# A change to a kernel

A Trainium2 kernel in raw Bass. Each change is traced through the code before it is run; then its result is given, and at the end why.

## The inputs

From the reference program:

~~~python
D_MODEL = 1024
BATCH = 1
SEQ = 1024
DEPTH = 1
DEC_BATCH = 1
DEC_SEQ = 64
PAST_LEN = 256
CHUNK = 64
MIX_WIDTH = D_MODEL
RWKV_WIDTH = MIX_WIDTH // 2
RWKV_HEAD = 64
RWKV_HEADS = RWKV_WIDTH // RWKV_HEAD
DECAY_LORA = 32
AAA_LORA = 32
GATE_LORA = 64
GLA_WIDTH = MIX_WIDTH - RWKV_WIDTH
GLA_HEADS = 4
GLA_DV = GLA_WIDTH // GLA_HEADS
GLA_DK = GLA_DV // 2
GLA_KEY_WIDTH = GLA_HEADS * GLA_DK
GLA_GATE_RANK = 16
GLA_TAU = 16.0
RWKV_PROJ = 3 * RWKV_WIDTH + DECAY_LORA + AAA_LORA + GATE_LORA
GLA_PROJ = 2 * GLA_KEY_WIDTH + GLA_WIDTH + GLA_GATE_RANK + GLA_WIDTH
IN_PROJ = RWKV_PROJ + GLA_PROJ
N_GROUPS = 4
EXPERTS_PER_GROUP = 4
N_EXPERTS = N_GROUPS * EXPERTS_PER_GROUP
TOP_K = 2
D_EXPERT = 512
RMS_EPS = 1e-6
LNX_EPS = 64e-5
kernel_name = "rwkv7_gla_hier_moe_streaming_step"
~~~

The reference program's inputs, by name, type and shape:

~~~text
x_prompt: float32 [1, 1024, 1024]
x_sample: float32 [1, 64, 1024]
c_prompt: float32 [1, 1024]
c_sample: float32 [1, 1024]
state_rwkv_shift: float32 [1, 1, 1664]
state_rwkv_wkv: float32 [1, 1, 8, 64, 64]
state_gla_kv: float32 [1, 1, 4, 64, 128]
w_ada: float32 [1, 1024, 6144]
b_ada: float32 [1, 6144]
norm1_g: float32 [1, 1024]
norm2_g: float32 [1, 1024]
w_in: float32 [1, 1024, 3216]
mu_shift: float32 [1, 1664]
w0: float32 [1, 512]
w_decay_up: float32 [1, 32, 512]
a0: float32 [1, 512]
w_a_up: float32 [1, 32, 512]
w_g_up: float32 [1, 64, 512]
k_k: float32 [1, 512]
k_a: float32 [1, 512]
r_k: float32 [1, 8, 64]
lnx_w: float32 [1, 512]
lnx_b: float32 [1, 512]
w_gla_gate_up: float32 [1, 16, 256]
b_gla_gate: float32 [1, 256]
gla_norm_g: float32 [1, 512]
w_out: float32 [1, 1024, 1024]
w_router_group: float32 [1, 1024, 4]
b_router_group: float32 [1, 4]
w_router_expert: float32 [1, 1024, 16]
b_router_expert: float32 [1, 16]
w_expert_gate: float32 [1, 16, 1024, 512]
w_expert_up: float32 [1, 16, 1024, 512]
w_expert_down: float32 [1, 16, 512, 1024]
w_ada_final: float32 [1024, 2048]
b_ada_final: float32 [2048]
normf_g: float32 [1024]
~~~

## The kernel

This version passes the check below. Parts that the changes do not touch are left out, as marked.

~~~python
from contextlib import ExitStack
import concourse.bass as bass
from concourse import mybir
F32 = mybir.dt.float32
I32 = mybir.dt.int32
U32 = mybir.dt.uint32
ALU = mybir.AluOpType
ACT = mybir.ActivationFunctionType
AX_X = mybir.AxisListType.X
P = 128
D = 1024
KT = D // P
SEQ = 1024
DEC = 64
T = SEQ + DEC
NP = SEQ // P
NT = NP + 1
RW = 512
NJ = RW // P
# ... lines 20 to 30 left out
    at, places = 0, []
# ... lines 32 to 59 left out
def build(nc, a, o, debug=None):
    ctx = ExitStack()
    with ctx:
        def sem(name):
            return nc.alloc_semaphore(name=name)
        def sb(name, shape, dt=F32):
            return ctx.enter_context(nc.sbuf_tensor(name, shape, dt))
# ... lines 67 to 74 stand in the diff
            "h2": dram("moe_input", (T, D)),
            "y": dram("expert_rows", (NTILE * P, D)),
        }
        banks = ctx.enter_context(nc.psum_tensor("banks", [P, 8 * 512], F32))
        psum = [banks[:, 512 * i:512 * i + 512] for i in range(8)]
        c = {
            "ident": sb("ident", [P, P]), "ones": sb("ones", [P, P]), "headones": sb("headones", [P, P]),
            "after": sb("after", [P, P]),
# ... lines 83 to 95 left out
            "block_expert": sb("block_expert", [1, NBO + 1], I32),
# ... lines 97 to 102 stand in the diff
            with nc.sbuf_tensor("xT", [P, KT, T], F32) as xT:
                c["xT"] = xT
                modulation_block(nc, a, d, c, psum)
                projection_block(nc, a, d, c, banks)
            recurrence_block(nc, a, o, d, c, psum)
        with nc.sbuf_tensor("final_rows", [P, 2, 3, D], F32) as final_rows:
            experts_block(nc, a, d, c, psum, final_rows)
# ... lines 110 to 115 stand in the diff
    for _ in range(count):
        pe.matmul(bank[:, 0:P], ident[:, :], ident[:, :], start=True, stop=True)
def over4(mask):
    return mask.unsqueeze(1).to_broadcast([mask.shape[0], 4, mask.shape[1]])
def need(eng, sem, value):
    if not isinstance(value, int) or value > 0:
        eng.wait_ge(sem, value)
def reg(eng, value):
    return value if isinstance(value, int) else eng.to_reg(value)
def modulation_block(nc, a, d, c, psum):
    with nc.cleanup_on_exit(), ExitStack() as ctx:
        def sem(name):
            return nc.alloc_semaphore(name=name)
        def sb(name, shape, dt=F32):
            return ctx.enter_context(nc.sbuf_tensor(name, shape, dt))
# ... lines 131 to 184 left out
        block = ctx.enter_context(nc.Block())
# ... lines 186 to 199 left out
        def _(pool):
# ... lines 201 to 211 left out
            nc.gpsimd.affine_select(out=c["ident"][:, :], in_=c["ones"][:, :], pattern=[[1, P]], compare_op=ALU.is_equal,
                                    fill=0.0, base=0, channel_multiplier=-1).then_inc(ident_made, 1)
            nc.gpsimd.affine_select(out=c["after"][:, :], in_=c["ones"][:, :], pattern=[[1, P]], compare_op=ALU.is_gt,
                                    fill=0.0, base=0, channel_multiplier=-1).then_inc(ident_made, 1)
            nc.gpsimd.affine_select(out=c["upto"][:, :], in_=c["ones"][:, :], pattern=[[1, P]], compare_op=ALU.is_ge,
                                    fill=0.0, base=0, channel_multiplier=-1).then_inc(ident_made, 1)
# ... lines 218 to 357 left out
def projection_block(nc, a, d, c, banks):
    with nc.cleanup_on_exit(), ExitStack() as ctx:
        sems = {}
        def sg(name):
            if name not in sems:
                sems[name] = nc.alloc_semaphore(name=name)
            return sems[name]
        def sb(name, shape, dt=F32):
            return ctx.enter_context(nc.sbuf_tensor(name, shape, dt))
# ... lines 367 to 369 left out
        up = sb("up", [P, P])
# ... lines 371 to 379 left out
        lora = sb("lora", [P, T])
# ... lines 381 to 383 left out
        out = {n: sb("out_" + n, [P, T]) for n in "ABKRWG"}
# ... lines 385 to 390 stand in the diff
        X2 = slice(SEQ, T)
        mod_bank = banks[:, 6 * 512:6 * 512 + P]
# ... lines 393 to 403 left out
        block = ctx.enter_context(nc.Block())
# ... lines 405 to 412 left out
        def of_bank(first, i, rows=P):
            three = banks[0:rows, 512 * first:512 * first + 1536].rearrange("p (c t) -> p c t", c=3)
            return three[:, 0:2, 0:352] if i == 0 else three[:, 2, 0:T - 704]
        def of_row(buf, i, rows=slice(0, P), at=0):
# ... lines 417 to 500 left out
        def _(pool):
# ... lines 502 to 504 left out
                nc.gpsimd.memset(raw[n][:, 0:1], 0.0).then_inc(sg("reset_filled"), 1)
# ... lines 506 to 511 stand in the diff
            def mod_store(j, u):
                *_, at = mod_piece(j, u)
                need(pool, sg("ada_added"), 3 * j + u + 1)
                for r in range(4):
                    pool.dma_start(d["mod"][:, bass.ds(at + P * r, P)], mod[32 * r:32 * r + 2, :]).then_inc(sg("ada_stored"), 16)
            def features(j):
# ... lines 518 to 526 left out
                for n, f in (("W", F_WG), ("G", F_BG), ("A", F_A), ("B", F_B), ("K", F_K), ("R", F_R)):
                    store(n, f + j, out[n], j + 1)
# ... lines 529 to 535 stand in the diff
            store("W", F_SG, out["W"], NJ + 1)
            store("A", F_GV + 2, out["A"], NJ + 2)
            store("G", F_SG + 1, out["G"], NJ + 1)
# ... lines 539 to 544 stand in the diff
        @block.tensor
        def _(pe):
# ... lines 547 to 551 left out
            def raise_rank(dst, lo_row, hi_row, src):
                for i, (lo, hi) in enumerate(CHUNKS):
                    mm = pe.matmul(out_of(dst, i), up[lo_row:hi_row, :], src[lo_row:hi_row, lo:hi], start=True, stop=True)
                return mm
            def head_sums(dst, src):
# ... lines 557 to 571 stand in the diff
                    if i == 0:
# ... lines 573 to 578 stand in the diff
                project(A, W["k"]).then_inc(sg("k_done"), 1)
                if j:
                    mod_turn(j - 1, 2)
                need(pe, sg("w_loaded_r"), 16 * (j + 1))
# ... lines 583 to 595 stand in the diff
                need(pe, sg("a_read"), j + 1)
                need(pe, sg("k_squared"), j + 1)
                head_sums(B, t2).then_inc(sg("norm_done"), 1)
                mod_turn(j, 1)
                need(pe, sg("v_read"), 2 * j + 2)
                raise_rank(A, 64, 128, lora).then_inc(sg("g_done"), 1)
                need(pe, sg("norm_read"), j + 1)
                need(pe, sg("rk_made"), j + 1)
                head_sums(B, t1).then_inc(sg("bonus_done"), 1)
# ... lines 605 to 621 left out
            for i, (lo, hi) in enumerate(CHUNKS):
                for s in range(2):
                    for r in range(4):
                        mm = pe.matmul(banks[32 * r:32 * r + 32, 512 * (A + i):512 * (A + i) + hi - lo], W["k"][:, 2 * r + s, 0:32],
                                       hT[:, 2 * r + s, lo:hi], start=s == 0, stop=s == 1)
            mm.then_inc(sg("k_done"), 1)
            mod_turn(NJ - 1, 2)
# ... lines 629 to 634 stand in the diff
            gla("ga0", A, ("made_A", NJ + 1))
            gla("gb0", B, ("made_B", NJ + 1))
            gla("va1", A, ("made_W", NJ + 1))
# ... lines 638 to 645 left out
        def _(act):
# ... lines 647 to 651 left out
            def unpack(n, src, read):
                third = banks[:, 512 * (src + 2):512 * (src + 2) + T - 704]
                nc.scalar.copy(raw[n][:, 1:705].rearrange("p (c t) -> p c t", c=2), of_bank(src, 0))
                nc.scalar.copy(raw[n][:, 705:SEQ + 1], third[:, 0:SEQ - 704]).then_inc(read, 1)
                nc.scalar.copy(raw[n][:, SEQ + 2:], third[:, SEQ - 704:]).then_inc(read, 1)
            def take(n, src, done, index):
                need(act, sg(n + "_mixed"), done * 2)
                unpack(n, src, sg(n + "_read"))
                nc.scalar.copy(raw[n][:, SEQ + 1:SEQ + 2], sh[:, index]).then_inc(sg(n + "_before"), 1)
# ... lines 661 to 664 left out
            unpack("v", B, sg("lora_read"))
            nc.scalar.copy(raw["v"][:, SEQ + 1:SEQ + 2], sh[:, 12:13]).then_inc(sg("lora_read"), 1)
            act.wait_ge(sg("lora_mixed"), 2)
# ... lines 668 to 673 stand in the diff
                need(act, sg("k_mixed"), 2 * j + 2)
                need(act, sg("norm_done"), j)
# ... lines 676 to 681 stand in the diff
                act.wait_ge(sg("a_done"), j + 1)
                need(act, sg("kka_made"), j)
                two_parts(sig_a, B, ACT.Sigmoid, bias=col("a0", j)).then_inc(sg("a_read"), 1)
# ... lines 685 to 700 left out
                two_parts(gate, A, ACT.Copy).then_inc(sg("g_read"), 1)
# ... lines 702 to 730 left out
            def out_gate(p, i, src):
# ... lines 732 to 735 left out
                two_parts(buf, src, ACT.Exp, scale=-1.0).then_inc(sg(name + "_exp"), 1)
                act.wait_ge(sg(name + "_exp"), p + 1)
                nc.scalar.activation(buf[:, :], buf[:, :], ACT.Ln, bias=1.0).then_inc(sg(name + "_log"), 1)
# ... lines 739 to 744 stand in the diff
            out_gate(0, 1, B)
            value("A", NJ + 1, A, "va1")
# ... lines 747 to 751 left out
        def _(dve):
# ... lines 753 to 759 left out
            def token_mix(n, dst, mu, done, index, step):
# ... lines 761 to 763 left out
                nc.vector.tensor_copy(shifts[:, index, 0:1], r[:, SEQ:SEQ + 1].unsqueeze(1)).then_inc(sg("shifts_made"), 1)
# ... lines 765 to 786 left out
                nc.vector.tensor_tensor(mod[:, :], mod_bank, b_mod[:, :], ALU.add).then_inc(sg("ada_added"), 1)
# ... lines 788 to 790 left out
            def features(j):
# ... lines 792 to 830 left out
                nc.vector.tensor_tensor(of_row(df, 1), of_bank(B, 1), of_row(mix["v"], 1), ALU.mult).then_inc(sg("bonus_used"), 1)
# ... lines 832 to 840 left out
                dve.wait_ge(sg("kk_normed"), j + 1)
# ... lines 842 to 847 stand in the diff
                nc.vector.tensor_tensor(out["B"][:, :], t3[:, :], em[:, :], ALU.mult).then_inc(sg("made_B"), 1)
# ... lines 849 to 855 left out
            def pair_of_heads(p):
# ... lines 857 to 859 left out
                nc.vector.tensor_scalar(of_row(df, 1), of_bank(B, 1), col("bg", p), 0.0, ALU.add, ALU.min).then_inc(sg("z_read"), 1)
# ... lines 861 to 894 left out
def recurrence_block(nc, a, o, d, c, psum):
    with nc.cleanup_on_exit(), ExitStack() as ctx:
        sems = {}
        def sg(name):
            if name not in sems:
                sems[name] = nc.alloc_semaphore(name=name)
            return sems[name]
        def sb(name, shape, dt=F32):
            return ctx.enter_context(nc.sbuf_tensor("mixer_" + name, shape, dt))
        ident, ones, headones = c["ident"], c["ones"], c["headones"]
        feats = [c["feats0"], sb("feats1", [P, F_TILES, P])]
        MT, RBT, RKT = [sb(n, [P, 2, 512]) for n in ("MT", "RBT", "RKT")]
        LT = sb("LT", [P, 2, 4, 64])
        LTo = sb("LTo", [64, 2, 2, 4, 64])
        LTm = sb("LTm", [P, 2, 2, 4, 64])
        TX = sb("TX", [P, 2, 2, 2, 4, 64])
# ... lines 911 to 919 stand in the diff
        S, Ss = sb("S", [P, NJ, 64]), sb("Ss", [P, NJ, P])
# ... lines 921 to 927 left out
        rows = sb("rows", [P, 3, D])
# ... lines 929 to 939 left out
        block = ctx.enter_context(nc.Block())
        def w(eng, name, value):
            need(eng, sg(name), value)
# ... lines 943 to 971 left out
        def _(sp):
# ... lines 973 to 984 left out
            def load_feats(n, m):
# ... lines 986 to 988 left out
                for lo, hi in ((0, 20), (28, 36)):
                    sp.dma_start(feats[u][:, lo:hi, 0:m], feat[:, lo:hi, cols]).then_inc(sg(f"feats{u}_loaded"), 16)
            def load_gates(n, m):
                u, cols = n % 2, bass.ds(n * P, m)
                w(sp, "yg_made", n - 1)
# ... lines 994 to 1027 stand in the diff
            def load_sample():
                w(sp, "x1_made", 2 * NP)
                for q, cols in HALF:
                    sp.dma_start(x[q, 0:512], x_all[1][:, cols]).then_inc(sg("x_loaded"), 16)
            def second_feats(lo, hi, name):
                sp.dma_start(feats[1][:, lo:hi, :], feat[:, lo:hi, P:2 * P]).then_inc(sg(name), 16)
# ... lines 1034 to 1036 left out
            def row(i, at):
                sp.dma_start(rows[:, i, :], d["mod"][0:1, at * D:(at + 1) * D].to_broadcast([P, D])).then_inc(sg("rows_loaded"), 16)
                for q, cols in HALF:
                    sp.dma_start(rows_s[q, i, :], d["mod"][1:2, at * D + cols.start:at * D + cols.stop].to_broadcast([DEC, 512])).then_inc(sg("rows_loaded"), 16)
# ... lines 1041 to 1043 left out
            def second_loads():
# ... lines 1045 to 1048 left out
                sp.dma_start(rbias[:, 0:NG], a["b_router_group"].to_broadcast([P, NG])).then_inc(sg("router_loaded"), 16)
                sp.dma_start(rbias[:, NG:], a["b_router_expert"].to_broadcast([P, NE])).then_inc(sg("router_loaded"), 16)
                part_of_w_out(0)
                part_of_w_out(1)
            def third_loads():
                part_of_w_out(2)
                part_of_w_out(3)
                sp.dma_start(h2[:, :], a["norm2_g"].to_broadcast([P, D])).then_inc(sg("rows_loaded"), 16)
                for q, cols in HALF:
                    sp.dma_start(x1[q, 0:512], a["norm2_g"][:, cols].to_broadcast([DEC, 512])).then_inc(sg("rows_loaded"), 16)
# ... lines 1059 to 1061 left out
            def later_loads():
                sp.dma_start(state_in[0:64, :].rearrange("v (h k) -> v h k", h=8), a["state_rwkv_wkv"].rearrange("l b h v k -> v (l b h) k")).then_inc(sg("state_loaded"), 16)
                gla_in = a["state_gla_kv"].rearrange("l b (p q) k v -> q k (l b p) v", q=2)
# ... lines 1065 to 1086 stand in the diff
            store(7, P)
            for i, (wkv_out, gla_out) in enumerate(((o[3], o[4]), (o[6], o[7]))):
# ... lines 1089 to 1099 left out
        def _(pe):
# ... lines 1101 to 1104 left out
            def scores(banks_, lhs, rhs, m, name):
# ... lines 1106 to 1197 left out
            def diagonal_scores(n, m):
                F = feats[n % 2]
                w(pe, *feats_of(n))
                for g in range(2):
                    w(pe, f"XX{g}_made", 3 * n - 1)
# ... lines 1203 to 1209 stand in the diff
                fA, fB, fK, fR, fV = [F[:, f:f + NJ, :] for f in (F_A, F_B, F_K, F_R, F_V)]
                fQD, fKI, fGV = F[:, F_QD:F_QD + 2, :], F[:, F_KI:F_KI + 2, :], F[:, F_GV:F_GV + 4, :]
                last = not m_next
                bk = back(n0, n, P, last) if n else {}
                def behind(*names):
                    for name in names:
                        if bk:
                            bk[name]()
# ... lines 1218 to 1233 left out
                def mt():
                    w(pe, "TKI_read", n1)
                    w(pe, "TGV_read", n1)
                    w(pe, "gvar_read", n0)
                    scores(psum[6:8], fK, fA, m, "MT")
# ... lines 1239 to 1282 left out
                else:
# ... lines 1284 to 1290 left out
                    behind("var")
                    tk()
# ... lines 1293 to 1310 stand in the diff
                        ready((f"TI{g}_made", 2 * n + 2), (f"XX{g}_made", 3 * n + 2))
                        for i in range(4):
                            mm = pe.matmul(psum[g][SECOND, 64 * i:64 * i + 64], LTo[:, u, g, i, :], TI[u][FIRST, g, i, :], start=True, stop=True)
# ... lines 1314 to 1418 left out
        @block.gpsimd
        def _(pool):
# ... lines 1421 to 1457 stand in the diff
                        w(pool, f"LT{g}_read", 3 * n + (3 if m == P else 1))
                        w(pool, f"X{g}_done", 3 * n - 3 + k - 3)
                        nc.gpsimd.tensor_tensor(LTm[0:m, k - 4, g, :, :], LT[0:m, g, :, :], over4(c["level"][0:m, k - 4, :]), ALU.mult).then_inc(sg(f"LTm{g}_made"), 1)
# ... lines 1461 to 1467 stand in the diff
            act.wait_ge(sg("eps_made"), 2)
            def flat(t):
                return t[:, :, :].rearrange("p a b -> p (a b)")
            def rsqrt(out, src, scale, e, m, ready, name, count):
                nc.scalar.activation(out, src, ACT.Ln, scale=scale, bias=eps[0:m, e:e + 1]).then_inc(sg(ready), 1)
                w(act, ready, count)
                nc.scalar.activation(out, out, ACT.Exp, scale=-0.5).then_inc(sg(name), 1)
            def back(n0, m):
# ... lines 1476 to 1490 left out
                def ht(half):
                    w(act, f"ht{half}_done", n0)
                    nc.scalar.copy(h2T[:, 4 * half:4 * half + 4, 0:m], psum[(0 if n0 == NP else 7, 1)[half]][:, :].rearrange("p (a b) -> p a b", a=4)[:, :, 0:m]).then_inc(sg(f"ht{half}_read"), 1)
# ... lines 1494 to 1498 left out
                def ht_sample():
                    w(act, "ht0_done", n0)
                    nc.scalar.copy(h2T[:, :, 0:DEC].rearrange("p (s q) n -> p q s n", s=2),
# ... lines 1502 to 1517 stand in the diff
                    w(act, f"YT{g}_done", 3 * n + k - 4)
                    nc.scalar.copy(low(XX[0:m, k - 3, g, :, :], k), low(pairs(psum[g], m), k)).then_inc(sg(f"XX{g}_made"), 1)
            def front(n, u, m, n0, n1, n2, m_next):
                first = n == 0
                yc, gvar, var, norm, ht = back(n0, P)[0:5]
                def take(bank, dst, name, free=None, scale=1.0):
# ... lines 1524 to 1526 left out
                    nc.scalar.activation(dst, bank, ACT.Copy, scale=scale).then_inc(sg(name + "_read"), 1)
                def xt():
                    for g in range(2):
                        w(act, f"TT{g}_made", 2 * n + 2)
                        w(act, "SA_done", n0)
                        for q in halves(m):
                            nc.scalar.copy(TTx[q, g, :, q], TT[u][q, g, :, :]).then_inc(sg(f"TTx{g}_made"), 1)
# ... lines 1534 to 1597 left out
        def _(dve):
# ... lines 1599 to 1611 left out
                nc.vector.tensor_tensor(four(dst, g, m), four_b(bank, m), mask(mk, m), ALU.mult).then_inc(sg(name + "_read"), 1)
            def back(n, u, m, n0):
# ... lines 1614 to 1661 left out
                def rt():
                    w(dve, "rt_done", n0)
                    dve.wait_ge(sg("router_loaded"), 64)
                    nc.vector.tensor_tensor(c["logits"][0:m, bass.ds(n - 1, 1), :].rearrange("p a b -> p (a b)"), psum[7 if n < NP else n - NP][0:m, 0:NG + NE], rbias[0:m, :], ALU.add).then_inc(sg("rt_read"), 1)
                return mu, yg, yr, add, norm, rt, add_sample, norm_sample
            def front(n, u, m, n0, n1, n2, m_next):
# ... lines 1668 to 1670 left out
                def scaled_states():
                    w(dve, "Y_done", n0)
                    w(dve, "S_made", n0)
                    for v in range(2):
                        q = slice(64 * v, 64 * v + 64)
                        nc.vector.tensor_tensor(Ss[q, :, q], S[q, :, :], c["decay_mid"][q, :, at].to_broadcast([64, NJ, 64]), ALU.mult).then_inc(sg("Ss_made"), 1)
                    w(dve, "O_done", n0)
                    w(dve, "G_made", n0)
# ... lines 1679 to 1688 stand in the diff
                            w(dve, f"TI{g}_made", 2 * n + k - 4)
                            to = low(TI[u][0:h_, g, :, :], k)
                            V.tensor_tensor(to, to, low(pairs(psum[2 + 2 * g], h_), k), ALU.subtract).then_inc(sg(f"TI{g}_made"), 1)
                        w(dve, f"YT{g}_done", 3 * n + k - 3)
                        w(dve, f"TT{g}_made", 2 * n + k - 4)
                        to = high(TT[u][0:m, g, :, :], k)
                        V.tensor_tensor(to, to, high(pairs(psum[3 + 2 * g], m), k), ALU.subtract).then_inc(sg(f"TT{g}_made"), 1)
                def attention():
                    for g in range(2):
                        w(dve, f"ATT{g}_done", n1)
                        w(dve, "O_done", n0)
                        V.tensor_tensor(ATT[0:m, :].rearrange("p (j g b) -> p g j b", j=2, g=2)[:, g, :, 0:m],
                                        psum[6 + g][0:m, 0:256].rearrange("p (j b) -> p j b", j=2)[:, :, 0:m],
                                        c["upto"][0:m, 0:m].unsqueeze(1).to_broadcast([m, 2, m]), ALU.mult).then_inc(sg(f"ATT{g}_read"), 1)
                def pair_of_masks(name, dst, mk, free):
# ... lines 1704 to 1709 stand in the diff
                    pair_of_masks("RKT", RKT, "upto", "Y_done")
# ... lines 1711 to 1731 left out
                for v in range(2):
                    q = slice(64 * v, 64 * v + 64)
                    nc.vector.tensor_tensor(G[q, :, :], Gs[q, v::2, :], psum[2][q, 0:256].rearrange("p (a b) -> p a b", a=2), ALU.add).then_inc(sg("G_added"), 1)
                w(dve, "G_added", 2 * n + 2)
# ... lines 1736 to 1741 stand in the diff
                    nc.vector.tensor_tensor(S[q, :, :], Ss[q, :, q], psum[2][q, 0:256].rearrange("p (a b) -> p a b", a=4), ALU.add).then_inc(sg("S_added"), 1)
                w(dve, "S_added", 2 * n + 2)
                nc.vector.tensor_tensor(S[:, :, :], S[:, :, :], c["decay_end"][:, :, at].to_broadcast([P, NJ, 64]), ALU.mult).then_inc(sg("S_made"), 1)
# ... lines 1745 to 1771 left out
def experts_block(nc, a, d, c, psum, final_rows):
    with nc.cleanup_on_exit(), ExitStack() as ctx:
        sems = {}
        def sg(name):
            if name not in sems:
                sems[name] = nc.alloc_semaphore(name="moe_" + name)
            return sems[name]
        def sb(name, shape, dt=F32):
            return ctx.enter_context(nc.sbuf_tensor("moe_" + name, shape, dt))
        ident, ones, after, logits, share = c["ident"], c["ones"], c["after"], c["logits"], c["share"]
# ... lines 1782 to 1791 left out
        earlier_i, earlier = sb("earlier_i", [P, 4, 4], I32), sb("earlier", [P, 4, 4])
# ... lines 1793 to 1830 left out
        up = a["w_expert_up"].rearrange("l e (k p) n -> p (l e) k n", p=P)
# ... lines 1832 to 1850 left out
        block = ctx.enter_context(nc.Block())
        def w(eng, name, value):
            need(eng, sg(name), value)
# ... lines 1854 to 1861 left out
        def _(sp):
# ... lines 1863 to 1897 left out
            def step(k):
# ... lines 1899 to 1905 left out
        def _(pool):
# ... lines 1907 to 1946 left out
            def step(k):
# ... lines 1948 to 2154 left out
            def then(op):
                done[0] += 1
                op.then_inc(sg("route_step"), 1)
                dve.wait_ge(sg("route_step"), done[0])
# ... lines 2159 to 2320 left out
def combine_block(nc, a, o, d, c, rows, banks):
    with nc.cleanup_on_exit(), ExitStack() as ctx:
        sems = {}
        def sg(name):
            if name not in sems:
                sems[name] = nc.alloc_semaphore(name="final_" + name)
            return sems[name]
        def sb(name, shape, dt=F32):
            return ctx.enter_context(nc.sbuf_tensor("final_" + name, shape, dt))
# ... lines 2330 to 2334 left out
        slots, share, ident = c["slots"], c["share"], c["ident"]
# ... lines 2336 to 2340 left out
        block = ctx.enter_context(nc.Block())
        def pair(n):
            return banks[:, 1024 * (n % 4):1024 * (n % 4) + 1024]
        def w(eng, name, value):
            need(eng, sg(name), value)
# ... lines 2346 to 2449 left out
~~~

## The check

Each version is built for the chip and then run in the instruction-level simulator with its race detector on. The run must end, and the outputs must be finite and agree with the reference within bounds. A version can fail by a data race, a semaphore race, a deadlock, NaN or inf, wrong values, a read of memory that it has not written, or a refusal by the build. The simulator fills memory that was never written with NaN and refuses most reads of bytes that still belong to an earlier tile. The race detector takes semaphore waits and drains, with what follows from them, as order. Queue order serves between TensorE's matmuls and transposes, except in the row-tile case below; on another engine it does not order a compute instruction's write after an earlier compute instruction's read, whatever the distance. It also counts as data races, when nothing orders them, two engines on one PSUM bank and 32-partition quadrant, reads included; two matmuls from different row tiles of one tiling mode into one bank and quadrant; and two Pool instructions in which different Q7 cores both read or both write the same 16 partitions, the cores being counted from each operand's start partition. A wait on an engine's compute instruction covers its earlier compute instructions. Most reads of SBUF or PSUM bytes last written under another tensor's name are refused, padding included.

## Change 1, to the kernel above

~~~diff
--- before.py
+++ after.py
@@ -67,8 +67,8 @@
         def dram(name, shape, dt=F32):
             return nc.dram_tensor(name, shape, dt, kind="Internal").ap()
         d = {
-            "scores": dram("block_scores", (P, 512)),
-            "inverse": dram("block_inverse", (P, 2, 512)),
+            "scores": dram("block_scores", (2, 16, 4 * DIAG)),
+            "inverse": dram("block_inverse", (2, 64, 256)),
             "mod": dram("mod_rows", (2, 8 * D)),
             "feat": dram("feature_major", (F_TILES * P, T)),
             "x1": dram("x_after_mixer", (T, D)),
@@ -97,6 +97,9 @@
             "share": sb("share", [P, NT, 2]),
             "shifts": sb("shifts", [P, 13, 2]),
             "by_place": sb("by_place", [P, 2, NE]),
+            "strict16": sb("strict16", [P, 16, 16]),
+            "ident16": sb("ident16", [P, 16, 16]),
+            "quarter": sb("quarter", [P, 4]),
         }
         with nc.sbuf_tensor("feats0", [P, F_TILES, P], F32) as feats0:
             c["feats0"] = feats0
@@ -110,6 +113,22 @@
             combine_block(nc, a, o, d, c, final_rows, banks)
         if debug:
             debug(nc, d, c)
+DIAG = 16 * 64 + 16
+def scores_of_half(d, u, h):
+    return d["scores"][u].rearrange("(j h) e -> h j e", h=2)[h, :, 0:4096].rearrange("j (p c) -> p j c", c=64)
+def diagonals(d, u):
+    return d["scores"][u].rearrange("m (b e) -> (m b) e", b=4)[:, 0:1024].rearrange("b (r c) -> b r c", c=64)[:, :, 0:16]
+def substitution(pool, U, N, V, part, strict, ident, m, then, last):
+    G_ = pool
+    then(G_.tensor_tensor(N[0:m], U[0:m], strict[0:m], ALU.mult))
+    then(G_.tensor_tensor(V[0:m], N[0:m], ident[0:m], ALU.add))
+    for r in range(14, 0, -1):
+        shape = [m, r, 15 - r]
+        to = part[0:m, 0:r * (15 - r)].rearrange("p (s t) -> p s t", s=r)
+        rows = V[0:m, 0:r, r + 1:16]
+        then(G_.tensor_tensor(to, N[0:m, 0:r, r:r + 1].to_broadcast(shape), V[0:m, r:r + 1, r + 1:16].to_broadcast(shape), ALU.mult))
+        add = G_.tensor_tensor(rows, rows, to, ALU.add)
+        (last if r == 1 else then)(add)
 def bank4(bank):
     return bank[:, :].rearrange("p (a b) -> p a b", a=4)
 def keep_running(pe, bank, ident, count):
@@ -385,6 +404,9 @@
         dg = sb("dg", [P, T])
         omka = sb("omka", [P, NJ])
         sh = sb("sh_state", [P, 13])
+        LTd = sb("LTd", [P, 2, 2, NJ, 64])
+        U16, N16, V16 = [sb(n, [P, 16, 16]) for n in ("first_U16", "first_N16", "first_V16")]
+        part16 = sb("first_part16", [P, 64])
         A, B = 0, 3
         CHUNKS = ((0, 352), (352, 704), (704, T))
         X1 = slice(0, SEQ)
@@ -506,6 +528,23 @@
             pool.wait_ge(sg("reset_filled"), 4)
             nc.gpsimd.memset(tiles(reset)[:, :, 0:1], 0.0).then_inc(sg("reset_made"), 1)
             nc.gpsimd.memset(reset[:, SEQ:SEQ + 1], 0.0).then_inc(sg("reset_made"), 1)
+            nc.gpsimd.memset(U16[:, :, :], -1.0).then_inc(sg("ones16"), 1)
+            nc.gpsimd.memset(V16[:, :, :], 1.0).then_inc(sg("ones16"), 1)
+            nc.gpsimd.memset(N16[:, :, :], 1.0).then_inc(sg("ones16"), 1)
+            pool.wait_ge(sg("ones16"), 3)
+            nc.gpsimd.affine_select(out=c["strict16"][:, :, :], in_=U16[:, :, :], pattern=[[-1, 16], [1, 16]], compare_op=ALU.is_gt,
+                                    fill=0.0, base=0, channel_multiplier=0).then_inc(sg("masks16"), 1)
+            nc.gpsimd.affine_select(out=c["ident16"][:, :, :], in_=V16[:, :, :], pattern=[[-1, 16], [1, 16]], compare_op=ALU.is_equal,
+                                    fill=0.0, base=0, channel_multiplier=0).then_inc(sg("masks16"), 1)
+            nc.gpsimd.affine_select(out=part16[:, 0:8], in_=N16[:, 0, 0:8], pattern=[[-16, 8]], compare_op=ALU.is_ge,
+                                    fill=0.0, base=0, channel_multiplier=1).then_inc(sg("masks16"), 1)
+            nc.gpsimd.affine_select(out=part16[:, 8:16], in_=N16[:, 0, 0:8], pattern=[[16, 8]], compare_op=ALU.is_gt,
+                                    fill=0.0, base=16, channel_multiplier=-1).then_inc(sg("masks16"), 1)
+            pool.wait_ge(sg("masks16"), 4)
+            nc.gpsimd.tensor_tensor(part16[:, 16:24], part16[:, 0:8], part16[:, 8:16], ALU.mult).then_inc(sg("masks16"), 1)
+            pool.wait_ge(sg("masks16"), 5)
+            nc.gpsimd.tensor_tensor(c["quarter"][:, :], part16[:, 16:20], part16[:, 20:24], ALU.add).then_inc(sg("masks16"), 1)
+            pool.wait_ge(sg("masks16"), 6)
             def store(n, row, src, ready):
                 need(pool, sg("made_" + n), ready)
                 pool.dma_start(feat[bass.ds(row * P, P), :], src[:, :]).then_inc(sg("stored_" + n), 16)
@@ -529,7 +568,19 @@
             for j in range(NJ):
                 features(j)
             mod_store(NJ - 1, 2)
+            pool.wait_ge(sg("first_scores_out"), 64)
+            for u in range(2):
+                pool.dma_start(U16[64 * u:64 * u + 64, :, :], diagonals(d, u)).then_inc(sg("first_U16_loaded"), 16)
             store("R", F_QD, out["R"], NJ + 1)
+            step = [0]
+            def then(op):
+                step[0] += 1
+                op.then_inc(sg("first_V16_step"), 1)
+                pool.wait_ge(sg("first_V16_step"), step[0])
+            pool.wait_ge(sg("first_U16_loaded"), 32)
+            substitution(nc.gpsimd, U16, N16, V16, part16, c["strict16"], c["ident16"], P, then, then)
+            for u in range(2):
+                pool.dma_start(d["inverse"][u], V16[64 * u:64 * u + 64, :, :].rearrange("p s t -> p (s t)")).then_inc(sg("first_V16_out"), 16)
             store("K", F_KI, out["K"], NJ + 1)
             store("A", F_GV, out["A"], NJ + 1)
             store("B", F_GV + 1, out["B"], NJ + 1)
@@ -539,6 +590,7 @@
             store("R", F_QD + 1, out["R"], NJ + 2)
             pool.wait_ge(sg("stored_V"), 16 * NJ)
             pool.wait_ge(sg("ada_stored"), 64 * 3 * NJ)
+            pool.wait_ge(sg("first_V16_out"), 32)
         def out_of(first, i, rows=P):
             lo, hi = CHUNKS[i]
             return banks[0:rows, 512 * (first + i):512 * (first + i) + hi - lo]
@@ -557,15 +609,23 @@
                 for i, (lo, hi) in enumerate(CHUNKS):
                     mm = pe.matmul(out_of(dst, i), c["headones"][:, :], src[:, lo:hi], start=True, stop=True)
                 return mm
-            def mod_turn(j, u):
-                pe.wait_ge(sg("lora_made"), 3)
-                need(pe, sg("ada_loaded"), 240 * j + 80 * (u + 1))
-                need(pe, sg("ada_added"), 3 * j + u)
-                for q in range(KT):
+            def mod_turn(j, u, ks=range(KT)):
+                if ks[0] == 0:
+                    pe.wait_ge(sg("lora_made"), 3)
+                    need(pe, sg("ada_loaded"), 240 * j + 80 * (u + 1))
+                    need(pe, sg("ada_added"), 3 * j + u)
+                for q in ks:
                     for r in range(4):
                         mm = pe.matmul(mod_bank[32 * r:32 * r + 32, :], c["cT"][:, q, :], w_mod[:, q, P * r:P * r + P],
                                        start=q == 0, stop=q == KT - 1)
-                mm.then_inc(sg("ada_done"), 1)
+                if ks[-1] == KT - 1:
+                    mm.then_inc(sg("ada_done"), 1)
+            def raise_two(src):
+                for i, (lo, hi) in enumerate(CHUNKS):
+                    w_mm = pe.matmul(out_of(A, i), up[0:32, :], src[0:32, lo:hi], start=True, stop=True)
+                    a_mm = pe.matmul(out_of(B, i), up[32:64, :], src[32:64, lo:hi], start=True, stop=True)
+                w_mm.then_inc(sg("w_done"), 1)
+                a_mm.then_inc(sg("a_done"), 1)
             pe.wait_ge(sg("w_loaded_v"), 16)
             for i, (lo, hi) in enumerate(CHUNKS):
                 for q in range(KT):
@@ -573,6 +633,18 @@
                         pe.wait_ge(sg(("h_even", "h_odd")[q % 2]), q // 2 * 2 + 2)
                     mm = pe.matmul(out_of(B, i), c["feats0"][:, W_FIRST + q, :], hT[:, q, lo:hi], start=q == 0, stop=q == KT - 1)
             mm.then_inc(sg("v_done"), 1)
+            def diagonal_pair(j):
+                need(pe, sg("diagonal_read"), j)
+                pe.wait_ge(sg("made_A"), j + 1)
+                pe.wait_ge(sg("made_B"), j + 1)
+                for u in range(2):
+                    for g in range(2):
+                        q = slice(64 * g, 64 * g + 64)
+                        for v in range(2):
+                            at = slice(P * u + 64 * v, P * u + 64 * v + 64)
+                            mm = pe.matmul(banks[64 * v:64 * v + 64, 7 * 512 + 64 * (2 * u + g):7 * 512 + 64 * (2 * u + g) + 64],
+                                           out["B"][q, at], out["A"][q, at], start=True, stop=True)
+                mm.then_inc(sg("diagonal_done"), 1)
             def features(j):
                 need(pe, sg("w_loaded_k"), 16 * (j + 1))
                 need(pe, sg("g_read"), j)
@@ -583,13 +655,15 @@
                 need(pe, sg("lora_read"), 2)
                 need(pe, sg("bonus_used"), j)
                 project(B, W["r"]).then_inc(sg("r_done"), 1)
+                if j:
+                    diagonal_pair(j - 1)
+                mod_turn(j, 0, range(0, KT // 2))
                 need(pe, sg("k_read"), 2 * j + 2)
+                need(pe, sg("r_read"), 2 * j + 2)
                 pe.wait_ge(sg("lora_made"), 3)
                 need(pe, sg("up_loaded"), 48 * (j + 1))
-                raise_rank(A, 0, 32, lora).then_inc(sg("w_done"), 1)
-                mod_turn(j, 0)
-                need(pe, sg("r_read"), 2 * j + 2)
-                raise_rank(B, 32, 64, lora).then_inc(sg("a_done"), 1)
+                raise_two(lora)
+                mod_turn(j, 0, range(KT // 2, KT))
                 need(pe, sg("w_loaded_v"), 16 * (j + 2))
                 need(pe, sg("w_read"), j + 1)
                 project(A, W["v"]).then_inc(sg("v_done"), 1)
@@ -629,6 +703,7 @@
             pe.wait_ge(sg("bonus_used"), NJ)
             gate_rank(0)
             gla("q0", A, ("dg_made", 1))
+            diagonal_pair(NJ - 1)
             gla("k0", B, ("z_read", 2))
             gla("va0", A, ("made_R", NJ + 1))
             gla("vb0", B, ("made_K", NJ + 1))
@@ -668,6 +743,9 @@
             nc.scalar.activation(lora[0:32, :], kk[0:32, :], ACT.Tanh).then_inc(sg("lora_made"), 1)
             nc.scalar.copy(lora[32:64, :], kk[32:64, :]).then_inc(sg("lora_made"), 1)
             nc.scalar.activation(lora[64:128, :], kk[64:128, :], ACT.Sigmoid).then_inc(sg("lora_made"), 1)
+            def keep_diagonal(j):
+                act.wait_ge(sg("diagonal_done"), j + 1)
+                nc.scalar.copy(LTd[:, :, :, j, :], banks[:, 7 * 512:7 * 512 + 256].rearrange("p (u g c) -> p u g c", u=2, g=2)).then_inc(sg("diagonal_read"), 1)
             def features(j):
                 act.wait_ge(sg("k_done"), j + 1)
                 take("k", A, j, bass.ds(4 + j, 1))
@@ -676,6 +754,8 @@
                 nc.scalar.activation(t2[:, :], mix["k"][:, :], ACT.Square, scale=col("kk", j)).then_inc(sg("k_squared"), 1)
                 act.wait_ge(sg("r_done"), j + 1)
                 take("r", B, j, bass.ds(j, 1))
+                if j:
+                    keep_diagonal(j - 1)
                 act.wait_ge(sg("w_done"), j + 1)
                 need(act, sg("prev_made"), j)
                 two_parts(sig_w, A, ACT.Sigmoid, bias=col("w0", j)).then_inc(sg("w_read"), 1)
@@ -739,6 +819,11 @@
                 act.wait_ge(sg(name + "_log"), p + 1)
                 nc.scalar.activation(buf[:, :], buf[:, :], ACT.Exp, scale=-1.0).then_inc(sg(name + "_sig"), 1)
             decays(0)
+            keep_diagonal(NJ - 1)
+            act.wait_ge(sg("diagonal_read"), NJ)
+            for u in range(2):
+                for h in range(2):
+                    act.dma_start(scores_of_half(d, u, h), LTd[64 * h:64 * h + 64, u].rearrange("p g i c -> p (g i) c")).then_inc(sg("first_scores_out"), 16)
             value("A", NJ, A, "va0")
             value("B", NJ, B, "vb0")
             out_gate(0, 0, A)
@@ -842,6 +927,7 @@
                 nc.vector.tensor_tensor(t3[:, :], kk[:, :], sig_a[:, :], ALU.mult).then_inc(sg("kka_made"), 1)
                 dve.wait_ge(sg("eprev_made"), j + 1)
                 need(dve, sg("stored_A"), 16 * j)
+                need(dve, sg("diagonal_done"), j)
                 nc.vector.tensor_tensor(out["A"][:, :], kk[:, :], eprev[:, :], ALU.mult).then_inc(sg("made_A"), 1)
                 dve.wait_ge(sg("kka_made"), j + 1)
                 need(dve, sg("stored_B"), 16 * j)
@@ -911,9 +997,9 @@
         TT = [TX[:, u, 0] for u in range(2)]
         TI = [TX[:, u, 1] for u in range(2)]
         XX = sb("XX", [P, 3, 2, 4, 64])
-        U16, N16, V16, VT16 = [sb(n, [64, 16, 16]) for n in ("U16", "N16", "V16", "VT16")]
+        U16, N16, V16 = [sb(n, [64, 16, 16]) for n in ("U16", "N16", "V16")]
         part16 = sb("part16", [64, 64])
-        strict16, ident16 = sb("strict16", [64, 16, 16]), sb("ident16", [64, 16, 16])
+        blocks = sb("blocks", [P, 2, 8, 16])
         TTx = sb("TTx", [P, 2, 4, P])
         ATT, tB, tK, tV, tGV, Gn, SA = [sb(n, [P, 512]) for n in ("ATT", "tB", "tK", "tV", "tGV", "Gn", "SA")]
         tKI = sb("tKI", [P, 256])
@@ -994,34 +1080,19 @@
                 w(sp, "yr_made", n - 1)
                 for lo, hi in ((20, 28), (36, 40)):
                     sp.dma_start(feats[u][:, lo:hi, 0:m], feat[:, lo:hi, cols]).then_inc(sg(f"gates{u}_loaded"), 16)
-            inverse = d["inverse"].rearrange("p t c -> p (t c)")
-            def zero_inverse():
-                sp.wait_ge(sg("XX_zeroed"), 1)
-                sp.dma_start(inverse, XX[:, 0:2].rearrange("p k g i c -> p (k g i c)")).then_inc(sg("inverse_zeroed"), 16)
-            def diagonal(at, b, h):
-                rows = d["scores"] if at is None else d["inverse"][:, at, :]
-                block = rows[16 * b:16 * b + 16, :].rearrange("s (h c) -> h s c", h=8)
-                return block[h, :, 16 * (b % 4):16 * (b % 4) + 16]
-            def blocks_out(n, m):
-                for g in range(2):
-                    w(sp, f"LT{g}_read", 3 * n + (3 if m == P else 1))
-                sp.dma_start(d["scores"][0:m, :], LT[0:m].rearrange("p g i c -> p (g i c)")).then_inc(sg("scores_out"), 16)
-                w(sp, "scores_out", 16 * (n + 1))
-                w(sp, "masks16", 2)
-                w(sp, "V16_made", n)
-                for b in range(m // 16):
-                    sp.dma_start(U16[8 * b:8 * b + 8, :, :], diagonal(None, b, slice(0, 8))).then_inc(sg("U16_loaded"), 16)
-            def blocks_in(n, m):
-                w(sp, "inverse_zeroed", 16)
-                w(sp, "TX_loaded", 16 * n)
-                w(sp, "V16_made", n + 1)
-                for b in range(m // 16):
-                    for at, v in enumerate((V16, VT16)):
-                        sp.dma_start(diagonal(at, b, slice(0, 8)), v[8 * b:8 * b + 8, :, :]).then_inc(sg("V16_out"), 16)
-                w(sp, "V16_out", 256 * n + 32 * (m // 16))
-                for g in range(2):
-                    w(sp, f"TTx{g}_made", 3 * (n - 1))
-                sp.dma_start(TX[0:m, n % 2].rearrange("p t g i c -> p (t g i c)"), inverse[0:m, :]).then_inc(sg("TX_loaded"), 16)
+            def load_diagonals(n):
+                w(sp, "scores_out", 32 * (n - 1) if n < NP else 32 * (NP - 2) + 16)
+                w(sp, "V16_made", n - 2)
+                sp.dma_start(U16[:, :, :], diagonals(d, n % 2)).then_inc(sg("U16_loaded"), 16)
+            def store_inverse(n):
+                w(sp, "V16_made", n - 1)
+                w(sp, "blocks_loaded", 16 * (n - 1))
+                sp.dma_start(d["inverse"][n % 2], V16[:, :, :].rearrange("p s t -> p (s t)")).then_inc(sg("V16_out"), 16)
+            def load_blocks(n, m):
+                w(sp, "V16_out", 16 * (n - 1))
+                w(sp, "TX_made", 2 * (n - 1))
+                of_tile = d["inverse"][n % 2].rearrange("(j b) (r c) -> (b r) j c", b=8, c=16)
+                sp.dma_start(blocks[0:m, n % 2], of_tile[0:m]).then_inc(sg("blocks_loaded"), 16)
             def load_x(n):
                 w(sp, "x1_made", 2 * n)
                 sp.dma_start(x[:, :], x_all[0][bass.ds(n * P, P), :]).then_inc(sg("x_loaded"), 16)
@@ -1065,22 +1136,21 @@
                 for q in range(2):
                     sp.dma_start(gin[64 * q:64 * q + 64, :, :], gla_in[q]).then_inc(sg("state_loaded"), 16)
             sp.dma_start(feats[0][:, F_EARLY:F_TILES, :], feat[:, F_EARLY:F_TILES, 0:P]).then_inc(sg("feats0_loaded"), 16)
-            zero_inverse()
-            blocks_out(0, P)
+            load_blocks(0, P)
             first_loads()
             load_x(0)
-            blocks_in(0, P)
-            blocks_out(1, P)
+            load_blocks(1, P)
             second_loads()
-            blocks_in(1, P)
             third_loads()
-            later_loads()
             for n in range(2, NT):
                 m = P if n < NP else DEC
                 load_feats(n, m)
+                load_diagonals(n)
                 load_gates(n, m)
-                blocks_out(n, m)
-                blocks_in(n, m)
+                if n == 2:
+                    later_loads()
+                store_inverse(n)
+                load_blocks(n, m)
                 load_x(n - 1)
                 store(n - 2, P)
             load_sample()
@@ -1203,7 +1273,7 @@
                 scores(psum[0:2], F[:, F_B:F_B + NJ, :], F[:, F_A:F_A + NJ, :], m, "LT")
             def product(n, k, g, m):
                 ready((f"TI{g}_made", 2 * n + k - 4), (f"LTm{g}_made", 2 * n + k - 3), (f"XX{g}_made", 3 * n + k - 4), (f"LT{g}_read", 3 * n + (3 if m == P else 1)),
-                      ("TX_loaded", 16 * (n + 1)))
+                      ("TX_made", 2 * (n + 1)))
                 by_halves(psum[g], LTm[:, k - 4, g, :, :], TI[n % 2][:, g, :, :], m, sg(f"X{g}_done"))
             def front(n, u, m, n0, n1, n2, m_next):
                 F = feats[u]
@@ -1293,18 +1363,20 @@
                     level(5)
                     tki()
                     behind("gvar")
-                    mt()
                     if m_next:
                         diagonal_scores(n + 1, m_next)
+                    mt()
+                    if not last:
+                        behind("wo0a")
                     rbt()
                     if not last:
-                        behind("wo0a")
+                        behind("wo1a")
                     rkt()
                     if not last:
-                        behind("wo1a")
+                        behind("wo0b")
                     att()
                     if not last:
-                        behind("wo0b", "wo1b")
+                        behind("wo1b")
                 if m == P:
                     for g in range(2):
                         w(pe, f"LT{g}_read", 3 * n + 3 + (3 if m_next == P else 1))
@@ -1421,37 +1493,22 @@
             nc.gpsimd.memset(XX[:, :, :, :, :], 0.0).then_inc(sg("XX_zeroed"), 1)
             nc.gpsimd.memset(eps[:, 0:1], LNX_EPS).then_inc(sg("eps_made"), 1)
             nc.gpsimd.memset(eps[:, 1:2], RMS_EPS).then_inc(sg("eps_made"), 1)
-            nc.gpsimd.memset(U16[:, :, :], -1.0).then_inc(sg("ones16"), 1)
-            nc.gpsimd.memset(V16[:, :, :], 1.0).then_inc(sg("ones16"), 1)
-            pool.wait_ge(sg("ones16"), 2)
-            nc.gpsimd.affine_select(out=strict16[:, :, :], in_=U16[:, :, :], pattern=[[-1, 16], [1, 16]], compare_op=ALU.is_gt,
-                                    fill=0.0, base=0, channel_multiplier=0).then_inc(sg("masks16"), 1)
-            nc.gpsimd.affine_select(out=ident16[:, :, :], in_=V16[:, :, :], pattern=[[-1, 16], [1, 16]], compare_op=ALU.is_equal,
-                                    fill=0.0, base=0, channel_multiplier=0).then_inc(sg("masks16"), 1)
             nc.gpsimd.memset(S[:, :, :], 0.0).then_inc(sg("zero_states"), 1)
             nc.gpsimd.memset(G[:, :, :], 0.0).then_inc(sg("zero_states"), 1)
             nc.gpsimd.memset(Ss[:, :, :], 0.0).then_inc(sg("zero_states"), 1)
             nc.gpsimd.memset(Gs[:, :, :], 0.0).then_inc(sg("zero_states"), 1)
             nc.gpsimd.memset(TTx[:, :, :, :], 0.0).then_inc(sg("zero_states"), 1)
-            pool.wait_ge(sg("masks16"), 2)
             step = [0]
             def then(op):
                 step[0] += 1
                 op.then_inc(sg("V16_step"), 1)
                 pool.wait_ge(sg("V16_step"), step[0])
-            def invert(n, m):
-                w(pool, "U16_loaded", 128 * min(n, 8) + 16 * (m // 16))
-                w(pool, "V16_out", 256 * n)
-                G_ = nc.gpsimd
-                then(G_.tensor_tensor(N16[:, :, :], U16[:, :, :], strict16[:, :, :], ALU.mult))
-                then(G_.tensor_tensor(V16[:, :, :], N16[:, :, :], ident16[:, :, :], ALU.add))
-                for r in range(14, 0, -1):
-                    shape = [64, r, 15 - r]
-                    part = part16[:, 0:r * (15 - r)].rearrange("p (s t) -> p s t", s=r)
-                    rows = V16[:, 0:r, r + 1:16]
-                    then(G_.tensor_tensor(part, N16[:, 0:r, r:r + 1].to_broadcast(shape), V16[:, r:r + 1, r + 1:16].to_broadcast(shape), ALU.mult))
-                    then(G_.tensor_tensor(rows, rows, part, ALU.add))
-                G_.tensor_copy(VT16[:, :, :], V16[:, :, :].rearrange("p s t -> p t s")).then_inc(sg("V16_made"), 1)
+            def invert(n):
+                w(pool, "U16_loaded", 16 * (n - 1))
+                w(pool, "V16_out", 16 * (n - 2))
+                def last(op):
+                    op.then_inc(sg("V16_made"), 1)
+                substitution(nc.gpsimd, U16, N16, V16, part16, c["strict16"], c["ident16"], 64, then, last)
             def masks(n, m):
                 for k in (4, 5):
                     for g in range(2):
@@ -1461,7 +1518,8 @@
             for n in range(NT):
                 m = P if n < NP else DEC
                 masks(n, m)
-                invert(n, m)
+                if n > 1:
+                    invert(n)
         @block.scalar
         def _(act):
             nc.scalar.preload_act_table_set("natural_log_exp_and_others")
@@ -1502,16 +1560,24 @@
                                    psum[7][:, :].rearrange("p (q s n) -> p q s n", q=4, s=2)).then_inc(sg("ht0_read"), 1)
                 return yc, gvar, var, norm, ht, norm_sample, ht_sample
             def lt(n, m):
-                w(act, "scores_out", 16 * n)
                 for g in range(2):
                     w(act, f"LT{g}_done", n + 1)
                     w(act, f"LTm{g}_made", 2 * n)
                     w(act, f"X{g}_done", 3 * n - 3)
+                    if n > 2:
+                        w(act, "scores_out", 32 * (n - 2))
                     bank = psum[g][:, :].rearrange("p (a b) -> p a b", a=4)
                     for q in halves(m):
                         nc.scalar.copy(LT[q, g, :, :], bank[q, :, q]).then_inc(sg(f"LT{g}_read"), 1)
-                    if m == P:
-                        nc.scalar.copy(LTo[:, n % 2, g, :, :], bank[0:64, :, 64:P]).then_inc(sg(f"LT{g}_read"), 1)
+                if n > 1:
+                    w(act, "U16_loaded", 16 * (n - 3))
+                    for g in range(2):
+                        w(act, f"LT{g}_read", 3 * n + m // 64)
+                    for h in range(m // 64):
+                        act.dma_start(scores_of_half(d, n % 2, h), LT[64 * h:64 * h + 64].rearrange("p g i c -> p (g i) c")).then_inc(sg("scores_out"), 16)
+                if m == P:
+                    for g in range(2):
+                        nc.scalar.copy(LTo[:, n % 2, g, :, :], psum[g][0:64, :].rearrange("p (a b) -> p a b", a=4)[:, :, 64:P]).then_inc(sg(f"LT{g}_read"), 1)
             def xk(n, k, m):
                 for g in range(2):
                     w(act, f"X{g}_done", 3 * n + k - 3)
@@ -1679,10 +1745,19 @@
                     for v in range(2):
                         q = slice(64 * v, 64 * v + 64)
                         nc.vector.tensor_tensor(Gs[q, v::2, :], G[q, :, :], c["gla_mid"][q, :, at].to_broadcast([64, 2, P]), ALU.mult).then_inc(sg("Gs_made"), 1)
+                def spread(n, m):
+                    w(dve, "blocks_loaded", 16 * (n + 1))
+                    for g in range(2):
+                        w(dve, f"TTx{g}_made", 3 * (n - 1))
+                    base = TX[0:m, n % 2, 0].rearrange("p g i (b c) -> p (g i) b c", b=4)
+                    V.tensor_tensor(base, blocks[0:m, n % 2].unsqueeze(2).to_broadcast([m, 8, 4, 16]),
+                                    c["quarter"][0:m, :].unsqueeze(1).unsqueeze(3).to_broadcast([m, 8, 4, 16]), ALU.mult).then_inc(sg("TX_made"), 1)
+                    w(dve, "TX_made", 2 * n + 1)
+                    V.transpose(TX[0:m, n % 2, 1].rearrange("p g i c -> p (g i c)"), TX[0:m, n % 2, 0].rearrange("p g i c -> p (g i c)")).then_inc(sg("TX_made"), 1)
                 def update(k):
                     for g in range(2):
                         if k == 4:
-                            w(dve, "TX_loaded", 16 * (n + 1))
+                            w(dve, "TX_made", 2 * (n + 1))
                         if k < 5 or m == P:
                             h_ = m if k < 5 else 64
                             w(dve, f"Y{g}_done", 2 * n + k - 3)
@@ -1704,6 +1779,7 @@
                     for g in range(2):
                         masked(f"{name}{g}", psum[6 + g], dst, g, mk, m, n0, n1, free)
                 if first:
+                    spread(0, P)
                     scaled_states()
                     pair_of_masks("MT", MT, "after", "G_done")
                     pair_of_masks("RBT", RBT, "upto", "Y_done")
@@ -1736,6 +1812,8 @@
                 nc.vector.tensor_tensor(G[:, :, :], G[:, :, :], c["gla_end"][:, :, at].to_broadcast([P, 2, P]), ALU.mult).then_inc(sg("G_made"), 1)
                 if not first and m_next:
                     rt()
+                if m_next:
+                    spread(n + 1, m_next)
                 w(dve, "SU_done", n1)
                 for v in range(2):
                     q = slice(64 * v, 64 * v + 64)
~~~

### Trace

**Step 1. Hunks in order.**
- DRAM: `block_scores` becomes (2, 16, 4*1040) and `block_inverse` becomes (2, 64, 256).
- New shared SBUF tensors: `strict16`, `ident16`, `quarter`.
- New helpers: `scores_of_half`, `diagonals`, `substitution`.
- Projection: new tensors `LTd`, `U16`, `N16`, `V16`, `part16`. Pool builds masks (`ones16`, `masks16`) and inverts tiles 0 and 1 (`first_U16_loaded`, `first_V16_step`, `first_V16_out`).
- Projection PE: `mod_turn` is split in halves, `raise_two` is added, and `diagonal_pair` writes PSUM bank 7 (`diagonal_done`, `diagonal_read`).
- Projection ACT and DVE: `keep_diagonal`, four DMAs (`first_scores_out`), and a `diagonal_done` wait before `out["A"]`.
- Recurrence: `blocks` is new, and `VT16`, `zero_inverse`, `blocks_out` and `blocks_in` go. `load_diagonals`, `store_inverse`, `load_blocks` and `spread` arrive, and `TX_made` replaces `TX_loaded`.
- Recurrence PE: `mt` moves behind `diagonal_scores`. ACT now issues the scores DMA.

**Step 2. DRAM addressing.** `scores_of_half` gives (64, 8, 64), and `LTd[64h:64h+64, u]` with `p (g i) c` also gives (64, 8, 64). In `diagonals`, row m = 2j+h has 4160 elements and block b starts at 1040b, that is row 16b, column 16b. The highest element read is 3*1040 + 15*64 + 15 = 4095, inside the 4096 written. No unwritten gap is read: the slice `[:, :, 0:16]` closes it.
`load_blocks` uses `(j b) (r c) -> (b r) j c`: b has stride 256, r has stride 16 with 16 values, so they merge. Partition 64h+16q+r receives row r of block (h, q), which agrees with the order m = (j h), then b.

**Step 3. Masks.** `quarter` multiplies p-16k >= 0 by 16k+16-p > 0, giving 1 at k = p//16. Columns k and k+4 are added, giving (p//16)%4. `U16` is -1, so `strict16` is -1 for t > s. Each use has its `masks16` wait (4, 5, 6). The values are right.

**Step 4. Mod halves and `raise_two`.** Could another `start=True` between the halves of `mod_turn(j, 0, ...)` clear bank 6? Between them come `raise_two` matmuls into banks 0-2 and 3-5 only. A first matmul clears bits in its own bank alone, so the sum survives. In `raise_two`, `up[0:32]` is row tile 0 into bank A+i and `up[32:64]` is row tile 32 into bank B+i. Different row tiles, different banks: no conflict.

**Step 5. `diagonal_pair`, by hand.** The write is
`banks[64 * v:64 * v + 64, 7 * 512 + 64 * (2 * u + g):...]` with operands `out["B"][q, at], out["A"][q, at]`, `q = slice(64 * g, 64 * g + 64)`.
- u=0, g=0, v=0: input partitions 0-63 (row tile 0), output partitions 0-63, bank 7, columns 0-63.
- u=0, g=0, v=1: row tile 0, output partitions 64-127, bank 7, columns 0-63.
- u=0, g=1, v=0: input partitions 64-127 (row tile 64), output partitions 0-63, bank 7, columns 64-127.
- u=0, g=1, v=1: row tile 64, output partitions 64-127, bank 7, columns 64-127.
- u=1 repeats this at columns 128-255.

Question: does anything order the first and third? They have disjoint columns, but the same bank 7 and the same quadrants 0 and 1, from row tiles 0 and 64 of one 64x64 tiling mode. The Trainium skill's PSUM page says that different row tiles may not access the same bank at the same time and that software must synchronise them; two such writes into one bank and quadrant raise the collision, disjoint columns included. The check states that queue order serves between TensorE instructions except across row tiles. The loop has no wait between matmuls: `need(pe, sg("diagonal_read"), j)` and the two `made_` waits stand before it, and only the last `mm` increments `diagonal_done`. The pair is unordered on the first call, j=0, issued from `features(1)`, and on every later call.

The other printed code separates these: `scores(psum[0:2], ...)` takes banks by g, where here the bank is 7 for both g.

**Step 6. Other accesses to `LTd`, `out["A"]`, `out["B"]`.** DVE writes `out["A"]` only after `diagonal_done` reaches j; `out["B"]` follows on the same engine, so that wait covers it. ACT reads bank 7 after `diagonal_done` reaches j+1, and PE rewrites it after `diagonal_read` reaches j. These are ordered. Whether bank 7 has another user in the left-out lines cannot be seen.

**Step 7. Deadlock in projection.** `diagonal_pair(j-1)` needs `made_B` of j, from DVE's `features(j-1)`, whose inputs PE issued earlier. At the tail, Pool waits for `first_scores_out` 64, ACT issues those four DMAs after `keep_diagonal(3)`, and PE issues `diagonal_pair(3)` after q0. Nothing printed in this chain depends on Pool's later stores.

**Step 8. Recurrence counts.** `load_diagonals(2)` waits for 32 and n=7 for 192. At n=8 the formula gives 32*6+16 = 208, which is six full tiles and one half: exact. `invert(2)` waits for `U16_loaded` 16 and `V16_out` 0. `store_inverse(2)` waits for `V16_made` 1 and `blocks_loaded` 16, so tile 0's read of `inverse[0]` has landed. `load_blocks(2)` waits for `V16_out` 16 and `TX_made` 2. In `lt(4)`, `U16_loaded` 16 protects `scores[0]`. `lt` waits for the previous tile's `scores_out` before rewriting `LT`. All close.

**Step 9. `spread`.** The operands have three free dimensions each at most: (8, 4, 16) with step 0 on one or two. The base writes zeros off the diagonal through `quarter`, so `TX` needs no earlier zeroing. DVE's transpose works on 32x32 blocks separately; each 64-column group holds its nonzero blocks in matching 32-row and 32-column bands, so the result is the wanted transpose. `TX_made` 2n+1 orders the two instructions.

**Step 10. Weighing.** Addressing, counts and values hold on the printed lines. The certain fault is step 5: eight matmuls per call put row tiles 0 and 64 into bank 7 on the same quadrants without a wait. It appears on every schedule in the projection block, ahead of the recurrence changes. The forecast is a report of a data race on PSUM bank 7 between TensorE matmuls of different row tiles.

Verdict before the run: it fails with a data race (chance of passing: 5 in 100).

### Result

The version failed with a data race.

~~~text
PsumBankConflict: PSUM bank conflict (core 0): PE WRITE(banks) and the earlier PE WRITE(banks) both use PSUM bank 7, partitions 0-31, and nothing orders them: the earlier instruction is PE instruction #405 and engine PE is only synchronized with PE instructions through #324. PSUM collision: two Tensor Engine matmuls from different row tiles (stationary operands at SBUF partitions 0 and 64, tiling mode 64x64) write the same PSUM bank quadrant (partitions 0-63 and 0-63) without ordering. The PE array runs different row tiles of one tiling mode concurrently; on trn2 this is NRT error 1004 (PSUM_COLLISION) at 4 or more fp32 columns per matmul and silently wrong sums at 1-2 columns.
Prior Instruction I-1264 :  PE Matmult wait:S[made_B]>=1 out=[dt.float32@banks_set+3584:[[4096, 64], [1, 64]]] in=[dt.float32@out_A_set:[[1088, 64], [1, 64]], dt.float32@out_B_set:[[1088, 64], [1, 64]]] start_tensor_calc=True stop_tensor_calc=True tile_size=(64, 64) tile_position=(0, 0) 
Current Instruction I-1266 :  PE Matmult out=[dt.float32@banks_set+3648:[[4096, 64], [1, 64]]] in=[dt.float32@out_A_set+69632:[[1088, 64], [1, 64]], dt.float32@out_B_set+69632:[[1088, 64], [1, 64]]] start_tensor_calc=True stop_tensor_calc=True tile_size=(64, 64) tile_position=(64, 0) 
~~~

## Trying a fix

Step 5 found this: instructions I-1264 and I-1266 are the g=0 and g=1 matmuls of `diagonal_pair`, row tiles 0 and 64, at `banks` offsets 3584 and 3648 in bank 7. The repair must complete every g=0 write before the first g=1 write; no printed bank is free.

~~~diff
--- before.py
+++ after.py
@@ -638,7 +638,10 @@
                 pe.wait_ge(sg("made_A"), j + 1)
                 pe.wait_ge(sg("made_B"), j + 1)
-                for u in range(2):
-                    for g in range(2):
-                        q = slice(64 * g, 64 * g + 64)
+                for g in range(2):
+                    if g:
+                        mm.then_inc(sg("diagonal_half"), 1)
+                        pe.wait_ge(sg("diagonal_half"), j + 1)
+                    q = slice(64 * g, 64 * g + 64)
+                    for u in range(2):
                         for v in range(2):
                             at = slice(P * u + 64 * v, P * u + 64 * v + 64)
~~~

Each call now issues four matmuls from row tile 0, waits for the last of them, then issues four from row tile 64. `diagonal_half` rises once per call, so `j + 1` is exact. Between calls `diagonal_read` already orders row tile 64 before the next row tile 0. Addresses and `diagonal_done` counts stay. The remaining risk is a second fault in the reordered recurrence, whose waits lie partly in left-out lines. Chance of passing: 77 in 100.

The patched version failed with a semaphore race.

~~~text
SemaphoreRace: DVE (I-7995) waits for semaphore $103 blocks_loaded >= 16, which can be met by SP (I-3051) (incremented it to 16) and also by SP (I-3055) (incremented it to 32): on hardware the wait may pass after either.
~~~

### A second try, on top of the first

The first fault is gone; one that it hid now shows. DVE's I-7995 is the wait in `spread(0, P)` for `blocks_loaded` 16. SP raises it to 16 by `load_blocks(0, P)` and to 32 by `load_blocks(1, P)`. The second's printed waits are for 0, so its sixteen increments can mix with the first's before tile 0's blocks have all landed. For n >= 2, `TX_made` at `2 * (n - 1)` proves only load n-2; load n-1 may be in flight, and the 16n waits have the same fault. The change's `load_blocks` set this off. Each load must follow the counted increments, so `load_blocks` itself must wait for `16 * n`. The counts of `U16_loaded`, `V16_out` and `scores_out` are ordered by their printed waits.

~~~diff
--- before.py
+++ after.py
@@ -1094,4 +1094,5 @@
             def load_blocks(n, m):
                 w(sp, "V16_out", 16 * (n - 1))
+                w(sp, "blocks_loaded", 16 * n)
                 w(sp, "TX_made", 2 * (n - 1))
                 of_tile = d["inverse"][n % 2].rearrange("(j b) (r c) -> (b r) j c", b=8, c=16)
~~~

Load n now starts only after loads 0 to n-1 have given all `16 * n` increments, so no later load can fill a counted wait, in `spread` or in `store_inverse`. The new wait depends only on DMAs that SP issued earlier, so it adds no cycle. The remaining risk is a further fault hidden behind this one, such as the moved `later_loads`, the regrouped early loads or the reordered PE stream, where left-out waits decide. Chance of passing: 70 in 100.

The patched version passed the check.

The passing run confirms both repairs together; it was not run on a chip. The second cures the race, giving up the overlap of loads 0 and 1. Three readings in the tries are false. "must complete every g=0 write before the first g=1 write": the reverse order, or a wait for each shared quadrant, would also do. "load n-1 may be in flight": for n >= 2, `V16_made` n-1 follows `masks(n)`, hence tile n-1's `product`, its `TX_made` and `blocks_loaded` 16n, so the later `16 * n` waits do not have "the same fault"; only load 1 was unordered. "Each load must follow the counted increments": one semaphore per slot of `blocks` would also do.

## Why change 1 failed

The first rule is on the Trainium skill's PSUM page: matmuls of different row tiles of one tiling mode may not be in one bank and quadrant together, and queue order does not separate them. Before the change the projection block had no `diagonal_pair`; SP cut the diagonals out of the stored scores.

The second rule: an increment that a wait did not count is safe when it is ordered after that wait or after the increments counted. Before the change, `blocks_in` waited for `TX_loaded` at `16 * n` before each load; the change's `load_blocks` had no such wait.

A chip would be harmed by the first fault: the page and the message give error 1004 at four or more fp32 columns, and each matmul writes 64.

The trace in hindsight. The forecast was right, and step 5 decided it: its first and third matmuls are I-1264 and I-1266. Its contrast with `scores` rested on a body left out.

In step 8, "so tile 0's read of `inverse[0]` has landed" does not follow from `blocks_loaded` 16, and "All close" is false: `load_blocks(0)` and `load_blocks(1)` are issued with no effective wait between them and share `blocks_loaded`, so 16 can mix increments of both. The skill's DMA page wants one semaphore per in-flight slot. `store_inverse(2)` is held back anyway, because `V16_made` 1 follows from `diagonal_scores(2)`, which comes after tile 1's `TX_made` and so `blocks_loaded` 32. `spread(0, P)` waits on the same 16, and nothing printed holds it back further. Step 10's claim that counts hold falls with it.

The second run stopped on exactly this wait, and the patched version passed once each load waited for the earlier ones. The first run, stopped in the projection block, had settled nothing about the recurrence.

To carry over. When a change adds matmuls whose operands start at different SBUF partitions, list bank, quadrant and row tile for each, and look for a completion wait between different row tiles that share a bank and quadrant. When two DMAs can be in flight on one semaphore, do not read a partial count as the first one's completion.
